# A change to a kernel

A Trainium2 kernel in raw Bass. Each change is traced through the code before it is run; then its result is given, and at the end why.

## The inputs

From the reference program:

~~~python
D_MODEL = 1024
BATCH = 1
SEQ = 512
DEPTH = 2
DEC_BATCH = 8
DEC_SEQ = 16
PAST_LEN = 1024
CHUNK = 64
HEAD_DIM = 64
H_RET = 6
H_SWA = 6
KV_SWA = 2
G_SWA = H_SWA // KV_SWA
H_CA = 4
MIX_WIDTH = (H_RET + H_SWA + H_CA) * HEAD_DIM
SWA_WINDOW = 128
SWA_PREV_CHUNKS = SWA_WINDOW // CHUNK
SWA_ROWS = SWA_PREV_CHUNKS * CHUNK
CA_PREV_CHUNKS = 8
CA_ROWS = CA_PREV_CHUNKS * CHUNK
REL_CLIP = 128
N_REL = 2 * REL_CLIP + 1
D_FF = 2816
CONV_W = 3
EPS = 1e-6
ROPE_BASE = 10000.0
NEG_INF = -1e30
SPLIT_HEADS = (H_RET, H_RET, H_RET, H_RET, H_SWA, KV_SWA, KV_SWA, H_CA, H_CA, H_CA)
SPLIT_SIZES = tuple(h * HEAD_DIM for h in SPLIT_HEADS)
IN_COLS = sum(SPLIT_SIZES)
kernel_name = "hybrid_streaming_encoder_step"
_drawn_inputs = setup_inputs
def setup_inputs(seed: int = 0) -> dict:
    key = jax.random.key(seed)
    ks = jax.random.split(key, 24)
    f32 = jnp.float32
    def nrm(k, shape, scale):
        return jax.random.normal(k, shape, f32) * scale
    swa_rows = min(SWA_ROWS, PAST_LEN)
    ca_rows = min(CA_ROWS, PAST_LEN)
    return {
        "x_prompt": nrm(ks[0], (BATCH, SEQ, D_MODEL), 1.0),
        "x_sample": nrm(ks[1], (DEC_BATCH, DEC_SEQ, D_MODEL), 1.0),
        "cache_swa_k": nrm(ks[2], (DEPTH, DEC_BATCH, swa_rows, KV_SWA, HEAD_DIM), 1.0),
        "cache_swa_v": nrm(ks[3], (DEPTH, DEC_BATCH, swa_rows, KV_SWA, HEAD_DIM), 1.0),
        "cache_ca_k": nrm(ks[4], (DEPTH, DEC_BATCH, ca_rows, H_CA, HEAD_DIM), 1.0),
        "cache_ca_v": nrm(ks[5], (DEPTH, DEC_BATCH, ca_rows, H_CA, HEAD_DIM), 1.0),
        "state_ret": nrm(ks[6], (DEPTH, DEC_BATCH, H_RET, HEAD_DIM, HEAD_DIM), 1.0),
        "state_ffn_conv": nrm(ks[7], (DEPTH, DEC_BATCH, CONV_W - 1, D_FF), 1.0),
        "w_in": nrm(ks[8], (DEPTH, D_MODEL, IN_COLS), D_MODEL ** -0.5),
        "w_out": nrm(ks[9], (DEPTH, MIX_WIDTH, D_MODEL), MIX_WIDTH ** -0.5),
        "attn_sinks": nrm(ks[10], (DEPTH, H_SWA), 0.5),
        "rel_bias_table": nrm(ks[11], (DEPTH, N_REL, H_CA), 0.1),
        "norm_mix": 1.0 + nrm(ks[12], (DEPTH, D_MODEL), 0.01),
        "norm_ffn": 1.0 + nrm(ks[13], (DEPTH, D_MODEL), 0.01),
        "w_gate": nrm(ks[14], (DEPTH, D_MODEL, D_FF), D_MODEL ** -0.5),
        "w_up": nrm(ks[15], (DEPTH, D_MODEL, D_FF), D_MODEL ** -0.5),
        "conv_w": nrm(ks[16], (DEPTH, CONV_W, D_FF), CONV_W ** -0.5),
        "conv_b": nrm(ks[17], (DEPTH, D_FF), 0.01),
        "w_down": nrm(ks[18], (DEPTH, D_FF, D_MODEL), D_FF ** -0.5),
        "norm_final": 1.0 + nrm(ks[19], (D_MODEL,), 0.01),
    }
def setup_inputs(seed=0):
    import zlib
    import numpy as np
    out = dict(_drawn_inputs(seed))
    spreads = {}
    factors = {'attn_sinks': 64.0,
     'rel_bias_table': 4.815,
     'norm_mix': 3.362,
     'norm_ffn': 4.892,
     'conv_b': 7.32,
     'norm_final': 32.353}
    for name, (base, spread) in spreads.items():
        noise = np.random.default_rng([zlib.crc32(name.encode()), seed]).standard_normal(out[name].shape)
        drawn = base * np.exp(spread * noise) if base else spread * noise
        out[name] = jnp.asarray(drawn.astype(out[name].dtype))
    for name, factor in factors.items():
        out[name] = (out[name] * factor).astype(out[name].dtype)
    return out
~~~

## The kernel

This version passes the check below. Parts that the changes do not touch are left out, as marked.

~~~python
import concourse.bass as bass
from concourse import mybir
from contextlib import ExitStack
F32 = mybir.dt.float32
F32R = mybir.dt.float32r
ALU = mybir.AluOpType
ACT = mybir.ActivationFunctionType
AX = mybir.AxisListType
DEPTH, D_MODEL, D_FF, HEAD_DIM = 2, 1024, 2816, 64
SEQ, STREAMS, STEP = 512, 8, 16
P = 128
PROMPT_BLOCKS = SEQ // P
# ... lines 13 to 102 left out
    def wait(self, engine, layer, key):
        engine.wait_ge(self.sem, layer * len(self.keys) + self.place[key])
def build(nc, x_in, consts, w_in, w_out, w_gu, w_down, gains, gain_final, conv_par, sinks, sinks_rows, rel, rel_rows,
# ... lines 106 to 108 left out
    with ctx:
# ... lines 110 to 187 left out
        TAB = sb("TAB", [P, H_CA, CA_CACHE])
        MS = sb("MS", [P, 5, P])
        CO = sb("CO", [P, 4, P])
        with ExitStack() as under:
            QC = sb("QC", [P, STREAMS, 2, 2 * STEP], scope=under)
            ZC = sb("ZC", [P, 4, P], scope=under)
            QS = sb("QS", [P, STREAMS, SWA_ROWS], scope=under)
            PROBS = sb("PROBS", [P, 2, CA_CACHE + STEP], scope=under)
            TURNED = sb("TURNED", [P, 2, 640], scope=under)
        QKT = sb("QKT", [P, 6, FRAMES])
        PSUM = ctx.enter_context(nc.psum_tensor("PSUM", [P, 8, 512], F32))
        def const(name):
            return CONST[:, _C[name][0]:_C[name][1]]
        IDENT, ONES = const("ident"), const("ones")
        WINDOW = const("window")
        raw_loaded = [sem(f"raw_loaded{s}") for s in range(2)]
        hi_ready = [sem(f"hi_ready{s}") for s in range(2)]
        lo_ready = [sem(f"lo_ready{s}") for s in range(2)]
        unit_used = [sem(f"unit_used{s}") for s in range(2)]
        const_loaded, once_loaded, gain_loaded = sem("const_loaded"), sem("once_loaded"), sem("gain_loaded")
        SP_X, ACT_X = (4, 5, 6, 7), (1, 2, 3)
        x_loaded = [sem(f"x_loaded{k}") for k in range(KT)]
        sinks_loaded = sem("sinks_loaded")
        ONCE = 16 * 2
        turned_loaded = sem("turned_loaded")
        states_loaded, rel_loaded, rel_rows_loaded = sem("states_loaded"), sem("rel_loaded"), sem("rel_rows_loaded")
        swa_loaded, swa_values_loaded = sem("swa_loaded"), sem("swa_values_loaded")
        cak_loaded = [sem(f"cak_loaded{s}") for s in range(2)]
        cav_loaded = [sem(f"cav_loaded{s}") for s in range(2)]
        hist_loaded = sem("hist_loaded")
        copied, attention_stored, tails_stored, y_stored = (sem("copied"), sem("attention_stored"),
                                                            sem("tails_stored"), sem("y_stored"))
        STORES = 4
        state_stored = sem("state_stored")
        NORMS = ("mix", "ffn")
        squares_step = signal("squares_step", [(n, k) for n in NORMS for k in range(2 * KT - 1)])
        column_sums = signal("column_sums", NORMS)
        head_raw, head_hi, head_lo = sem("head_raw"), sem("head_hi"), sem("head_lo")
        head_frames_hi, head_frames_lo = sem("head_frames_hi"), sem("head_frames_lo")
        HEAD_FRAMES, HEAD_WIDTH = slice(0, HALF_PROMPT), GROUP_WIDTH[0]
        head_zeros, head_square, head_added = sem("head_zeros"), sem("head_square"), sem("head_added")
        root_ready = signal("root_ready", NORMS)
        rstd_ready = signal("rstd_ready", ("mix columns", "mix", "ffn"))
        normed_hi = signal("normed_hi", [(n, k) for n in NORMS for k in range(KT)])
        normed_lo = signal("normed_lo", [(n, k) for n in NORMS for k in range(KT)])
        residual = sem("residual")
        RESIDUALS = KT * (1 + FFN_HALVES)
        grouped = signal("grouped", [(g, b) for g in range(GROUPS) for b in range(SAMPLE)])
        token_ready = signal("token_ready", [(g, b) for g in range(GROUPS) for b in range(BLOCKS)])
        in_copied = signal("in_copied", range(FEATURES))
        turned = signal("turned", range(BLOCKS))
        qk_ready = signal("qk_ready", range(BLOCKS))
        rotary_step = signal("rotary_step", [(b, s) for b in range(BLOCKS) for s in range(5)])
        zeroed = signal("zeroed", ["retention", "queries", "swa queries", "new rows"])
        jobs, taker = [], {}
        def job(key, engine):
            jobs.append(key)
            taker[key] = engine
        def score_jobs(unit):
            kind, i = unit
            if kind == "swa":
                return [("swa scores", i, kv, g) for g in (0, 2) for kv in range(KV_SWA)]
            if kind == "ca":
                return [("ca scores", i, h) for h in range(H_CA if i else 2)]
            if kind == "swa sample":
                return [("swas scores", a) for a in range(3)]
            return [("cas scores", i, a) for a in range(2)]
        def turn_jobs(unit):
            kind, i = unit
            if kind == "swa":
                return [("swa turn", i, g) for g in range(G_SWA)]
            if kind == "ca":
                return [("ca turn", i, h) for h in range(H_CA if i else 1)]
            if kind == "swa sample":
                return [("swas turn", a) for a in range(4)]
            return [("cas turn", i, a) for a in range(2)]
        def out_jobs(unit):
            kind, i = unit
            if kind == "swa sample":
                return [("swas out", a) for a in range(2)]
# ... lines 268 to 275 stand in the diff
        for u in ATT_UNITS[:2]:
            for k in score_jobs(u):
                job(k, "dve")
        for n in range(-1, len(ATT_UNITS)):
            for u in ATT_UNITS[n + 1:n + 2]:
                for k in turn_jobs(u):
                    job(k, "act")
            for u in ATT_UNITS[n + 3:n + 4]:
                for k in score_jobs(u):
                    job(k, "act" if u[0] == "swa sample" else "dve")
            for u in ATT_UNITS[n + 1:n + 2]:
                for k in repeat_jobs(u):
                    job(k, "act")
            if n == len(ATT_UNITS) - 1:
                for b in range(BLOCKS):
                    job(("mix", b), "dve")
            for u in ATT_UNITS[max(n, 0):n + 1]:
                for k in out_jobs(u):
                    job(k, "dve")
            if n == CAS_BACK:
                job(("cas back",), "dve")
        MIXED_PARTS = [("swa", 0), ("swa", 1), ("sample", 0), ("ca", 0), ("ca", 1)]
        REPEATED = [u for u in ATT_UNITS if repeat_jobs(u)]
        order = {k: n for n, k in enumerate(jobs)}
        FIRST_BANK = (OUT_BANK - len(jobs)) % 8
        att_done = signal("att_done", jobs)
        out_dve = signal("out_dve", [k for k in jobs if taker[k] == "dve"])
        out_act = signal("out_act", [k for k in jobs if taker[k] == "act"])
        mixed_hi = signal("mixed_hi", list(range(BLOCKS)) + MIXED_PARTS)
        mixed_lo = signal("mixed_lo", MIXED_PARTS)
        RET_STEPS = [[("scores", 0)]]
        for b in range(PROMPT_BLOCKS):
            RET_STEPS.append([("state", b), ("out", b), ("scores", b + 1)])
        RET_STEPS += [[("out", SAMPLE), ("sample state", 0)], [("sample state", 1), ("sample state", 2)], []]
        def ret_slots(b):
            return slice(RET_OUT, RET_OUT + 3) if b < SAMPLE else slice(RET_Q, RET_Q + 3)
        RET_JOBS = [k for step in RET_STEPS for k in step]
        RET_BANK = {"scores": 4, "state": 2, "out": 3}
        SAMPLE_STATE_BANK = (2, 6, 7)
        ret_done = signal("ret_done", RET_JOBS)
        ret_dve = signal("ret_dve", [("scores", 0)] + [k for b in range(PROMPT_BLOCKS)
                                                       for k in (("state", b), ("scores", b + 1))]
                         + [("sample state", a) for a in range(3)])
        ret_act = signal("ret_act", [("out", b) for b in range(BLOCKS)])
        def ret_bank(key):
            kind, i = key
            if kind == "scores":
                return PSUM[:, 4:6, 0:384]
            return PSUM[:, SAMPLE_STATE_BANK[i] if kind == "sample state" else RET_BANK[kind], :]
        def taken(key):
            return {"dve": out_dve, "act": out_act}[taker[key]]
        def bank(key, width=512):
            return PSUM[:, (order[key] + FIRST_BANK) % 8, 0:width]
        sinks_negated = sem("sinks_negated")
        def score_parts(u):
            return 2 if u[0] == "swa" or u[0] == "ca" and u[1] else 1
        row_max = signal("row_max", [(u, part) for u in ATT_UNITS if u[0] != "swa" for part in range(score_parts(u))])
        shift_ready = signal("shift_ready", [(u, part) for u in ATT_UNITS if u[0].startswith("swa")
                                             for part in range(score_parts(u))])
        EXPS = {"swa": H_SWA, "ca": H_CA, "swa sample": 0, "ca sample": 3}
        exp_done = signal("exp_done", [(u, h) for u in ATT_UNITS for h in range(EXPS[u[0]])])
        sink_diff = signal("sink_diff", [u for u in ATT_UNITS if u[0] == "swa"])
        sink_exp = signal("sink_exp", [u for u in ATT_UNITS if u[0].startswith("swa")])
        denominator = signal("denominator", [u for u in ATT_UNITS if u[0] != "ca"])
        inverse = signal("inverse", ATT_UNITS)
        inverted = signal("inverted", REPEATED)
        probs_scaled = signal("probs_scaled", [u for u in ATT_UNITS if u[0] == "swa sample"])
        state_sum = signal("state_sum", list(range(PROMPT_BLOCKS)) + [("s", a) for a in range(3)])
        ret_stat = signal("ret_stat", [(b, s) for b in range(BLOCKS) for s in range(5)]
                          + ["variance", "inverse"])
        ret_scaled, ret_gated = signal("ret_scaled", ["scaled"]), signal("ret_gated", ["gated"])
        ret_root = signal("ret_root", ["root"])
        states_zeroed = signal("states_zeroed", ["states"])
        window_added = signal("window_added", ["window"])
        spread_q = signal("spread_q", ["queries"])
        spread_k = signal("spread_k", range(H_RET))
        queries_spread = signal("queries_spread", ["ca", "swa"])
        pool_passed, sync_passed = sem("pool_passed"), sem("sync_passed")
        pads_zeroed, hist_placed = sem("pads_zeroed"), sem("hist_placed")
        gate_copied = sem("gate_copied")
# ... lines 356 to 377 left out
        def product_wait(engine, l, n, extra=0):
# ... lines 379 to 493 left out
        def mixed_part(x, part):
            kind, pair = part
# ... lines 496 to 500 left out
        def mixed_source(part):
            kind, pair = part
# ... lines 503 to 521 left out
        def _(sp):
# ... lines 523 to 536 left out
            for l in range(DEPTH):
# ... lines 538 to 557 left out
                def load_keys(r):
                    att_done.wait(sp, l, ("cas scores", r - 1, 1))
                    for b2 in range(2):
                        sp.dma_start(CAK[:, b2, :, :], ca_kt[l, 2 * r + b2]).then_inc(cak_loaded[b2], 16)
                def load_values(r):
                    att_done.wait(sp, l, ("cas out", r - 1))
# ... lines 564 to 610 left out
        def _(pool):
# ... lines 612 to 656 left out
            for l in range(DEPTH):
# ... lines 658 to 684 left out
                att_done.wait(pool, l, ("cas out", 3))
# ... lines 686 to 761 left out
        def _(act):
# ... lines 763 to 807 left out
            def exps(l, u):
# ... lines 809 to 819 left out
                elif kind == "ca":
# ... lines 821 to 852 left out
            def take_turns(l, u):
                kind, i = u
                for m, k in enumerate(turn_jobs(u)):
# ... lines 856 to 860 left out
                    elif kind == "ca":
# ... lines 862 to 864 left out
                        src, dst = bank(k, 4 * SWA_ROWS), PTS[:, 4 * SWA_ROWS * m:4 * SWA_ROWS * (m + 1)]
                    else:
                        w = P if m else 512
                        src, dst = bank(k, w), TURNED[:, i % 2, 512 * m:512 * m + w]
                    out_act.done(nc.scalar.activation(dst, src, ACT.Copy), k)
            def take_repeat(l, u):
                for k in repeat_jobs(u):
                    n = G_SWA if u[0] == "swa" else H_CA // 2
                    att_done.wait(act, l, k)
                    out_act.done(nc.scalar.activation(repeated(u)[:, 0:n, :], bank(k, P * n)
                                                      .rearrange("p (s n) -> p s n", s=n), ACT.Copy), k)
            act.dma_start(GAIN[:, :, :, :], gains).then_inc(gain_loaded, 16)
            act.dma_start(X[:, 0, :], x_in[:, 0, :]).then_inc(x_loaded[0], 16)
            for k in ACT_X:
                act.dma_start(X[:, k, :], x_in[:, k, :]).then_inc(x_loaded[k], 16)
            act.wait_ge(head_zeros, 1)
            nc.scalar.activation(MEAN[:, 0:1], MS[:, 0, 0:1], ACT.Copy)
            def head_squares(tiles):
                for k in tiles:
                    act.wait_ge(x_loaded[k], 16)
                    nc.scalar.activation(F[:, k, :], X[:, k, :], ACT.Square).then_inc(head_square, 1)
            act.wait_ge(head_raw, 16)
            nc.scalar.activation(WH[:, 0, 0:HEAD_WIDTH], RAW[:, 0, 0:HEAD_WIDTH], ACT.Copy).then_inc(head_hi, 1)
            act.wait_ge(gain_loaded, 16)
            act.wait_ge(x_loaded[0], 16)
            gain = GAIN[:, 0, 0, 0:1]
            nc.scalar.activation(XNH[:, 0, HEAD_FRAMES], X[:, 0, HEAD_FRAMES], ACT.Copy, scale=gain).then_inc(head_frames_hi, 1)
            normed_hi.done(nc.scalar.activation(XNH[:, 0, HEAD_FRAMES.stop:], X[:, 0, HEAD_FRAMES.stop:], ACT.Copy, scale=gain),
                           ("mix", 0))
            act.wait_ge(raw_loaded[0], 16)
            nc.scalar.activation(WH[:, 0, HEAD_WIDTH:], RAW[:, 0, HEAD_WIDTH:], ACT.Copy).then_inc(hi_ready[0], 1)
            norm_hi(0, "mix", 0, KT, [1])
            hi(0, 1)
            norm_hi(0, "mix", 0, KT, range(2, 4))
            head_squares(range(3))
            norm_hi(0, "mix", 0, KT, range(4, KT))
            act.dma_start(CONST[:, :], consts).then_inc(const_loaded, 16)
            head_squares(range(3, 5))
            act.dma_start(SINK[:, :, :], bass.AP(tensor=sinks.tensor, offset=sinks.offset,
                                                 ap=[[0, P], [1, DEPTH * H_SWA]])).then_inc(sinks_loaded, 16)
            act.dma_start(SINKR[0:SWA_ROWS, :], sinks_rows).then_inc(sinks_loaded, 16)
            act.dma_start(GAINF[:, :], gain_final).then_inc(once_loaded, 16)
            act.dma_start(CONVP[:, :, :, :], conv_par).then_inc(once_loaded, 16)
            for l in range(DEPTH):
                for n in range(2, IN_UNITS):
                    hi(l, n, width=unit_width(n))
                    if l == 0 and n == 2:
                        head_squares(range(5, KT - 1))
                    if n == 4:
                        act.wait_ge(const_loaded, 16)
                        norm(l, "mix")
                        rstd_ready.wait(act, l, "mix columns")
                    for g in range(GROUPS):
                        if n == GROUP_UNIT[g] + KT // SLABS:
                            take_group(l, g)
                    f = n - 2 - FEATURE_UNIT
                    if n == FEATURE_UNIT + 1:
                        take_qk(l, 0)
                    if 1 <= f <= BLOCKS:
                        take_retention(l, f - 1)
                    if 0 <= f < PROMPT_BLOCKS:
                        take_qk(l, f + 1)
                for u in ATT_UNITS[:2]:
                    exps(l, u)
                ret_stat.wait(act, l, "variance")
                ret_root.done(nc.scalar.activation(VAR[:, :, :], VAR[:, :, :], ACT.Sqrt), "root")
                for n, u in enumerate(ATT_UNITS):
                    take_turns(l, u)
                    if n and n + 1 != SWA_SAMPLE:
                        for v in ATT_UNITS[n + 1:n + 2]:
                            exps(l, v)
                    if n + 2 == SWA_SAMPLE:
                        exps(l, ATT_UNITS[n + 2])
                    take_repeat(l, u)
                    if n == OUT_WEIGHTS:
                        for m in range(2):
                            hi(l, OUT_UNIT + m)
                for b in range(BLOCKS):
                    att_done.wait(act, l, ("mix", b))
                    src = bank(("mix", b), 3 * P).rearrange("p (t n) -> p t n", t=3)
# ... lines 945 to 951 stand in the diff
                act.wait_ge(once_loaded, ONCE)
                for m in range(2, KT + 1):
                    hi(l, OUT_UNIT + m)
                    if m > 2:
                        norm_hi(l, "ffn", 1, l * RESIDUALS + 2 * KT, [m - 3])
                product_wait(act, l, OUT_UNIT + KT - 1)
                norm_hi(l, "ffn", 1, l * RESIDUALS + 2 * KT, range(EARLY, KT))
                hi(l, FFN_UNIT + 1)
                norm(l, "ffn")
                def block_round(t, name):
                    if name[0] == "a":
                        act.wait_ge(quarters_loaded[t % 2], quarters_count(l, t))
                    else:
                        act.wait_ge(sum_done, sum_count(l, t, name))
                    g, q, h = run_index(t, name), ring_slot(t, name), t // FF_HALF
                    if g >= RING:
                        act.wait_ge(block_used, block_count(l, t, name) - RING)
                    elif q < RING - 1:
                        n = (DOWN_UNIT, KT - 1) if h else (FFN_UNIT, PLAIN - 1)
                        product_wait(act, l, n[0] + q // 2, n[1])
                    elif h:
                        act.wait_ge(block_used, slot_left(l, 0, (q,)))
                    nc.scalar.activation(block_slot(t, name)[0], block_source(t, name), ACT.Copy).then_inc(block_hi, 1)
                def frame_round(name):
                    step = {"b11": 3, "b12": 3, "b21": KT - 1, "b22": KT - 1}.get(name, name)
                    act.wait_ge(frame_step, frame_count(l, step, FRAME_STEPS))
                    if name[0] == "t":
                        product_wait(act, l, FFN_UNIT + 1, PLAIN - 1)
                    out = B12H[:, :, :] if name == "b12" else frame_part(name)[0]
                    nc.scalar.activation(out, frame_source(name), ACT.Copy).then_inc(frame_hi, 1)
                def tap(t):
                    n = l * FF_TILES + t
                    act.wait_ge(hist_placed, n + 1)
                    act.wait_ge(product_done, CREDIT + 2 * n)
                    act.wait_ge(gate_copied, CREDIT + 2 * n + 2)
                    nc.scalar.activation(CT[:, :], GP[:, 2:], ACT.Copy, scale=conv_par_of(l, t)(2)).then_inc(tap_done, 1)
                def gelu(t):
                    act.wait_ge(conv_step, CREDIT + 2 * (l * FF_TILES + t) + 2)
                    nc.scalar.activation(CT[:, :], CT[:, :], ACT.Gelu_apprx_tanh, bias=conv_par_of(l, t)(3))\
                        .then_inc(gelu_done, 1)
                def y_round(t):
                    if t == FF_HALF:
                        product_wait(act, l, DOWN_UNIT + 1, KT - 1)
                    act.wait_ge(product_done, CREDIT + 2 * (l * FF_TILES + t) + 2)
                    nc.scalar.activation(YH[:, t % FF_HALF, :], YT[:, :], ACT.Copy).then_inc(y_hi, 1)
                def take_first(t):
                    act.wait_ge(block_used, block_count(l, t, "a11"))
                    act.wait_ge(folded, 4 * folded_before(l, t))
                    act.wait_ge(up_copied, CREDIT + l * FF_TILES + PLAIN)
                    nc.scalar.activation(RS[:, 0:HALF], block_bank("a11"), ACT.Copy).then_inc(first_taken, 1)
                def take_gate_rows(t):
                    n = l * FF_TILES + t
                    act.wait_ge(block_used, block_count(l, t, "a22"))
                    act.wait_ge(conv_step, CREDIT + 2 * n)
                    act.wait_ge(tails_kept, CREDIT + 2 * n)
                    for a in range(2):
                        for out, src in zip(gate_rows(a), gate_parts(a, PSUM[:, a, 0:HALF])):
                            last = nc.scalar.activation(out, src, ACT.Copy)
                        last.then_inc(gate_copied, 1)
                def take_up_rows(t):
                    n = l * FF_TILES + t
                    act.wait_ge(block_used, block_count(l, t, "a12"))
                    act.wait_ge(product_done, CREDIT + 2 * n)
                    act.wait_ge(up_copied, CREDIT + n)
                    nc.scalar.activation(halves(UT[:, :]), PSUM[:, 2:4, 0:HALF], ACT.Copy).then_inc(up_copied, 1)
                def down_round(j, h, m):
                    if m == 0:
                        act.wait_ge(block_used, slot_left(l, h, (2 * j, 2 * j + 1)))
                    if m and h == FFN_HALVES - 1 and l == DEPTH - 1:
                        n = DOWN_UNIT + j
                        act.wait_ge(raw_loaded[n % 2], 16 * unit_use(l, n, FFN_EXTRA + m) + 16)
                        act.wait_ge(block_used, block_count(l, *LAYER_BLOCKS[-1]))
                        nc.scalar.activation(kept_weights(m, j)[0], RAW[:, n % 2, 0:DOWN_SPLIT[j] * P], ACT.Copy)\
                            .then_inc(hi_ready[n % 2], 1)
                        return
                    hi(l, DOWN_UNIT + j, h * FFN_EXTRA + m, DOWN_SPLIT[j] * P)
                hi(l, FFN_UNIT + 2, 0)
                tap(0)
                hi(l, FFN_UNIT + 3, 0)
                gelu(0)
# ... lines 1032 to 1132 left out
        def _(dve):
# ... lines 1134 to 1161 left out
            def take(l, key, instruction):
                return out_dve.done(instruction, key)
# ... lines 1164 to 1281 left out
            def place_ca_queries(l):
# ... lines 1283 to 1288 left out
                queries_spread.done(last, "ca")
# ... lines 1290 to 1300 left out
            def take_scores(l, u):
                kind, i = u
                if kind == "swa":
                    count, w0 = swa_keys(i)
                    scores = PS[:, :].rearrange("p (h n) -> p h n", h=H_SWA)[:, :, w0:]
                    for part, (g, first, end) in enumerate(((0, 0, 4), (2, 4, 6))):
# ... lines 1307 to 1315 left out
                        out_dve.wait(dve, l, k)
                        shift = small(u, "shift", 6)[:, first:end]
                        shift_ready.done(nc.vector.scalar_tensor_tensor(
                            out=shift, in0=shift, scalar=-1.0, in1=NSINK[:, bass.ds(l, 1), first:end]
                            .rearrange("p a h -> p (a h)"), op0=ALU.mult, op1=ALU.min), (u, part))
# ... lines 1321 to 1324 left out
                elif kind == "ca":
# ... lines 1326 to 1328 left out
                    for h, k in enumerate(score_jobs(u)):
# ... lines 1330 to 1335 left out
                        if h % 2:
                            first, end = (h - 1, h + 1) if i else (0, H_CA)
                            shift = small(u, "shift", 4)[:, first:end]
                            out_dve.wait(dve, l, k)
# ... lines 1340 to 1352 left out
                else:
                    p, top = sample_probs(i), small(u, "shift", 8)
                    for a, k in enumerate(score_jobs(u)):
                        att_done.wait(dve, l, k)
                        cols = slice(CA_CACHE, CA_WIDTH) if a else slice(0, CA_CACHE)
                        if a:
                            out_dve.wait(dve, l, score_jobs(u)[0])
                        take(l, k, biased_scores(p[:, cols], bank(k, STEP if a else CA_CACHE), STAB[:, cols],
                                                 top[:, 1 + a:2 + a], top[:, 1:2] if a else LOWEST))
                    out_dve.wait(dve, l, score_jobs(u)[-1])
                    row_max.done(nc.vector.tensor_scalar(top[:, 0:1], top[:, 2:3], -1.0, None, ALU.mult), (u, 0))
            def finish_probs(l, u):
# ... lines 1365 to 1373 left out
                if u in REPEATED[3:]:
                    out_dve.wait(dve, l, out_jobs(REPEATED[REPEATED.index(u) - 3])[0])
# ... lines 1376 to 1381 left out
                elif kind == "ca":
# ... lines 1383 to 1403 left out
            def take_out(l, u):
                kind, i = u
                for a, k in enumerate(out_jobs(u)):
                    att_done.wait(dve, l, k)
                    if kind in ("swa", "ca"):
# ... lines 1409 to 1446 left out
            for l in range(DEPTH):
# ... lines 1448 to 1470 left out
                for n, u in enumerate(ATT_UNITS):
# ... lines 1472 to 1491 left out
                    if n == CAS_BACK:
                        att_done.wait(dve, l, ("cas back",))
                        for h2 in range(2):
                            rows = slice(64 * h2, 64 * h2 + 64)
                            src = bank(("cas back",)).rearrange("p (b a h t) -> p h a b t", b=STREAMS, a=2, h=2)[rows, h2]
                            last = nc.vector.tensor_copy(MS[rows, 3:5, :].rearrange("p a (b t) -> p a b t", t=STEP), src)
                        take(l, ("cas back",), last)
                for part in MIXED_PARTS:
                    mixed_hi.wait(dve, l, part)
                    mixed_lo.done(nc.vector.tensor_tensor(mixed_part(XNL, part), mixed_source(part),
                                                          mixed_part(XNH, part).bitcast(F32), ALU.subtract), part)
# ... lines 1503 to 1794 left out
        def _(pe):
# ... lines 1796 to 1977 left out
            def scores(l, u):
# ... lines 1979 to 1994 left out
                for a, key in enumerate(score_jobs(u)):
                    free_bank(l, key)
                    if kind == "ca":
# ... lines 1998 to 2011 left out
                    else:
                        for b2 in range(2):
                            b = 2 * i + b2
                            if a == 0:
                                queries_spread.wait(pe, l, "ca")
# ... lines 2017 to 2023 left out
            def turns(l, u):
                kind, i = u
                for a, key in enumerate(turn_jobs(u)):
# ... lines 2027 to 2034 left out
                    elif kind == "ca":
# ... lines 2036 to 2059 left out
            def outs(l, u):
                kind, i = u
                for a, key in enumerate(out_jobs(u)):
# ... lines 2063 to 2070 left out
                                probs = PTS[:, :].rearrange("p (g n) -> p g n", g=G_SWA)[:, :, 256 * kv + P * kb:][:, :, 0:P]
                                last = mm(bank(key, G_SWA * P)[rows].rearrange("p (g n) -> p g n", g=G_SWA),
                                          T[:, i - 1 + kb, SWA_V, rows], probs, start=kb == first, stop=kb == 1)
                    elif kind == "ca":
                        for pair in range(H_CA // 2):
                            for kb in range(i + 1):
                                for a2 in range(2):
                                    rows = slice(64 * a2, 64 * a2 + 64)
                                    c = P * ((i + 1) * (2 * pair + a2) + kb)
                                    last = mm(bank(key)[rows, P * pair:P * pair + P], T[:, kb, CA_V + pair, rows],
                                              ca_turned(i)[:, c:c + P], start=kb == 0, stop=kb == i)
                    elif kind == "swa sample":
                        pe.wait_ge(swa_values_loaded, 16 * (l + 1))
                        first = SWA_ROWS * (STREAMS + 4 * a)
                        mm(bank(key, 4 * SWA_ROWS), T[:, SAMPLE, SWA_V, :], PTS[:, first:first + 4 * SWA_ROWS], stop=False)
                        for b in range(4 * a, 4 * a + 4):
                            last = mm(bank(key)[:, SWA_ROWS * (b - 4 * a):SWA_ROWS * (b - 4 * a + 1)], SWV[:, b, :],
                                      PTS[:, SWA_ROWS * b:SWA_ROWS * (b + 1)], start=False, stop=b == 4 * a + 3)
                    else:
                        for b2 in range(2):
                            pe.wait_ge(cav_loaded[b2], 16 * (4 * l + i + 1))
                        for tb in range(5):
                            for b2 in range(2):
                                for pair in range(2):
                                    r0 = 32 * (2 * b2 + pair)
                                    c = P * tb + r0
                                    v = (CAV[:, b2, tb, P * pair:P * (pair + 1)] if tb < 4
                                         else T[:, SAMPLE, CA_V + pair, :])
                                    last = mm(bank(key, P)[r0:r0 + 32], TURNED[:, i % 2, c:c + 32], v, start=tb == 0, stop=tb == 4)
                    att_done.done(last, key)
            def turn_retention(l):
                ret_gated.wait(pe, l, "gated")
                for b in range(BLOCKS):
                    key = ("mix", b)
                    free_bank(l, key)
                    for c in range(3):
                        last = nc.tensor.transpose(bank(key)[:, P * c:P * c + P], T[:, b, ret_slots(b).start + c, :], IDENT)
                    att_done.done(last, key)
            for s in unit_used:
                nc.tensor.sem_inc(s, CREDIT)
            pe.wait_ge(head_zeros, 1)
            for _ in range(3):
                nc.tensor.matmul(PSUM[:, 6, :], MS[:, 0, :], MS[:, 0:4, :].rearrange("p a n -> p (a n)"), start=True, stop=True)
            for l in range(DEPTH):
                for g in range(GROUPS):
                    for kk in range(KT // SLABS):
                        token_products(l, g, kk, (lambda k: normed_lo.wait(pe, l, ("mix", k))) if g == 0 else None,
                                       sums=g == 0 and kk == 3)
                turn(l, 0)
                token_ready.wait(pe, l, (VALUES, 2))
                for f in range(FEATURES):
                    for e in range(f):
                        if FEATURE_BANK[e] == FEATURE_BANK[f] and FEATURE_BANK[f] not in FEATURE_BANK[e + 1:f]:
                            in_copied.wait(pe, l, e)
                    if FEATURE_BANK[f] == 6:
                        qk_ready.wait(pe, l, SAMPLE)
                    product(l, FEATURE_UNIT + f, mixed, FEATURE_BANK[f])
                    retention_step(l, f)
                ret_dve.wait(pe, l, ("sample state", 2))
                turns(l, ATT_UNITS[0])
                in_copied.wait(pe, l, FEATURES - 1)
                scores(l, ATT_UNITS[2])
                for n, u in enumerate(ATT_UNITS):
                    for v in ATT_UNITS[n + 1:n + 2]:
                        turns(l, v)
                    for v in ATT_UNITS[n + 3:n + 4]:
                        scores(l, v)
                    for v in ATT_UNITS[n + 1:n + 2]:
                        repeats(l, v)
                    if n == len(ATT_UNITS) - 1:
                        turn_retention(l)
                    outs(l, u)
                    if n == CAS_BACK:
                        free_bank(l, ("cas back",))
                        out_dve.wait(pe, l, ("cas out", 3))
                        for i in range(4):
                            last = nc.tensor.transpose(bank(("cas back",))[:, P * i:P * (i + 1)], CO[:, i, :], IDENT)
                        att_done.done(last, ("cas back",))
                def first_out_product():
                    n, (h0, l0) = OUT_UNIT, (WH[:, OUT_UNIT % 2, :], WL[:, OUT_UNIT % 2, :])
                    last_unit = ATT_UNITS[-1]
                    pe.wait_ge(lo_ready[n % 2], CREDIT + unit_use(l, n) + 1)
                    out_act.wait(pe, l, repeat_jobs(last_unit)[0])
                    out_dve.wait(pe, l, out_jobs(ATT_UNITS[-2])[-1])
                    for tiles, high, low in ((range(3), SAMPLE, None), (range(3, 3 + G_SWA), ("sample", 0), ("sample", 0)),
                                             (range(3 + G_SWA, KT), ("ca", 1), ("ca", 1))):
                        mixed_hi.wait(pe, l, high)
                        for x, weights in ((XNH, (h0, l0)), (XNL, (h0,))):
                            if x is XNL and low:
                                mixed_lo.wait(pe, l, low)
                            elif x is XNL:
                                out_dve.wait(pe, l, ("mix", SAMPLE))
                            for k in tiles:
                                for w in weights:
                                    for a in range(2):
                                        last = nc.tensor.matmul(PSUM[:, OUT_BANK + a, 0:HALF], w[:, P * k:P * (k + 1)],
                                                                x[:, k, HALF * a:HALF * (a + 1)],
                                                                start=k == 0 and x is XNH and w is h0,
                                                                stop=k == KT - 1 and x is XNL)
                    last.then_inc(unit_used[n % 2], 1)
                first_out_product()
                for m in range(1, KT):
                    if m >= 2:
                        pe.wait_ge(residual, l * RESIDUALS + KT + m - 1)
                    product(l, OUT_UNIT + m, mixed, OUT_BANK + 2 * (m % 2))
                def gate(f, ready=None):
                    pe.wait_ge(gate_copied, CREDIT + 2 * (l * FF_TILES + f))
                    product(l, FFN_UNIT, normed_ffn, 0, f, ready=ready)
                def up(f):
                    pe.wait_ge(up_copied, CREDIT + l * FF_TILES + f)
                    product(l, FFN_UNIT + 1, normed_ffn, 2, f)
                def block_product(t, name, moving, out, start, stop):
                    pe.wait_ge(block_lo, block_count(l, t, name))
                    if t <= PLAIN + 2:
                        pe.wait_ge(frame_lo, frame_count(l, moving, FRAME_PARTS))
                    wh, wl = block_slot(t, name)
                    for k in range(KT // 2):
                        xh, xl = frame_tile(moving, k)
                        for p, (w, x) in enumerate(((wh, xh), (wh, xl), (wl, xh))):
                            last = nc.tensor.matmul(out, w[:, P * k:P * (k + 1)], x,
                                                    start=start and k == 0 and p == 0,
                                                    stop=stop and k == KT // 2 - 1 and p == 2)
                    return last
                def folded_block(t, name):
                    block_product(t, name, MOVING[name], block_bank(name), True, True).then_inc(block_used, 1)
                def direct_block(t, name, first_bank):
                    block_product(t, name, f"b{name[2]}1", PSUM[:, first_bank, 0:HALF], name[2] == "1", name[2] == "2")
                    block_product(t, name, f"b{name[2]}2", PSUM[:, first_bank + 1, 0:HALF], name[2] == "1", name[2] == "2")\
                        .then_inc(block_used, 1)
                def gate_and_up(t):
                    n, i, taken = l * FF_TILES + t, folded_before(l, t), 4 * (folded_before(l, t) - 1)
                    behind_direct = t - 1 in DIRECT or t == PLAIN
                    if behind_direct:
                        pe.wait_ge(gate_copied, CREDIT + 2 * n)
                    if i:
                        pe.wait_ge(first_taken, i)
                    if t == FF_HALF:
                        pe.wait_ge(residual, l * RESIDUALS + 3 * KT - 1)
                    if t in DIRECT:
                        if i:
                            pe.wait_ge(folded, taken + 1)
                        direct_block(t, "a21", 0)
                        direct_block(t, "a22", 0)
                        if behind_direct:
                            pe.wait_ge(up_copied, CREDIT + n)
                        if i:
                            pe.wait_ge(folded, taken + 3)
                        direct_block(t, "a11", 2)
                        direct_block(t, "a12", 2)
                        return
                    folded_block(t, "a11")
                    if i:
                        pe.wait_ge(folded, taken + 1)
                    folded_block(t, "s2")
                    if behind_direct:
                        pe.wait_ge(up_copied, CREDIT + n)
                    if i:
                        pe.wait_ge(folded, taken + 3)
                    if t == FF_HALF:
                        pe.wait_ge(residual, l * RESIDUALS + 3 * KT)
                    folded_block(t, "s1")
                    folded_block(t, "s3")
                    if i:
                        pe.wait_ge(folded, taken + 4)
                    folded_block(t, "a12")
                    pe.wait_ge(gate_copied, CREDIT + 2 * n)
                    folded_block(t, "a22")
# ... lines 2238 to 2346 left out
    L, S = DEPTH, STREAMS
# ... lines 2348 to 2444 left out
~~~

## The check

Each version is built for the chip and then run in the instruction-level simulator with its race detector on. The run must end, and the outputs must be finite and agree with the reference within bounds. A version can fail by a data race, a semaphore race, a deadlock, NaN or inf, wrong values, a read of memory that it has not written, or a refusal by the build. The simulator fills memory that was never written with NaN and refuses most reads of bytes that still belong to an earlier tile. The race detector takes semaphore waits and drains, with what follows from them, as order. Queue order serves between TensorE's matmuls and transposes, except in the row-tile case below; on another engine it does not order a compute instruction's write after an earlier compute instruction's read, whatever the distance. It also counts as data races, when nothing orders them, two engines on one PSUM bank and 32-partition quadrant, reads included; two matmuls from different row tiles of one tiling mode into one bank and quadrant; and two Pool instructions in which different Q7 cores both read or both write the same 16 partitions, the cores being counted from each operand's start partition. A wait on an engine's compute instruction covers its earlier compute instructions. Most reads of SBUF or PSUM bytes last written under another tensor's name are refused, padding included.

## Change 1, to the kernel above

~~~diff
--- before.py
+++ after.py
@@ -268,8 +268,8 @@
             return [({"swa": "swa out", "ca": "ca out", "ca sample": "cas out"}[kind], i)]
         def repeat_jobs(unit):
             return [("repeat", *unit)] if unit[0] in ("swa", "ca") else []
-        ATT_UNITS = [("ca sample", 0), ("ca", 0), ("ca sample", 1), ("swa", 1), ("ca sample", 2), ("swa", 2), ("ca sample", 3),
-                     ("swa sample", 0), ("ca", 2), ("swa", 3), ("ca", 3), ("swa", 0), ("ca", 1)]
+        ATT_UNITS = [("ca sample", 0), ("ca", 0), ("ca sample", 1), ("swa", 1), ("ca sample", 2), ("swa", 2), ("ca", 2),
+                     ("swa sample", 0), ("ca", 3), ("swa", 3), ("ca sample", 3), ("swa", 0), ("ca", 1)]
         OUT_WEIGHTS = 9
         CAS_BACK = ATT_UNITS.index(("ca sample", 3)) + 2
         SWA_SAMPLE = ATT_UNITS.index(("swa sample", 0))
@@ -945,7 +945,9 @@
                     mixed_hi.done(nc.scalar.activation(mixed_cols(XNH, b, 0, 3), src, ACT.Copy), b)
                 att_done.wait(act, l, out_jobs(ATT_UNITS[-1])[-1])
                 for part in MIXED_PARTS:
-                    if part[0] != "sample":
+                    if part[0] == "sample":
+                        out_dve.wait(act, l, ("cas back",))
+                    else:
                         out_dve.wait(act, l, out_jobs((part[0], 1 if part[0] == "ca" else 0))[0])
                     mixed_hi.done(nc.scalar.activation(mixed_part(XNH, part), mixed_source(part), ACT.Copy), part)
                 act.wait_ge(state_stored, 16 * (l + 1))
~~~

### Trace

1. Hunk 1 reorders `ATT_UNITS`: old places 6, 8, 10 held cas 3, ca 2, ca 3; new places 6, 8, 10 hold ca 2, ca 3, cas 3. It touches the job order, each job's PSUM bank, signal counts, `REPEATED`, and `CAS_BACK`. Hunk 2 makes ACT wait for `("cas back",)` before it reads the "sample" part, instead of skipping any wait.

2. Derived numbers. `CAS_BACK` was 6 + 2 = 8 and becomes 10 + 2 = 12. `SWA_SAMPLE` stays 7. There are 13 units, so n = 12 is the last trip. The count of jobs is unchanged, since each unit's jobs depend only on its kind and i. `REPEATED` swaps swa 3 and ca 3; both stay at places 4 and 5.

3. Does PE still issue in job order? The job loop at n = 12 appends five mix jobs, `("ca out", 1)`, then `("cas back",)`. PE at n = 12 runs `turn_retention(l)`, `outs(l, u)`, then the `CAS_BACK` block. A middle trip, n = 5, gives turns of unit 6, scores of unit 8, repeat of unit 6, out of unit 5 in both. At n = -1, the job list has turns of unit 0 and scores of unit 2, as PE does before its loop. The orders agree.

4. Does the late cas back make a cycle? PE waits `("cas out", 3)`, which DVE takes at n = 10. DVE waits for cas back at n = 12 after its out. ACT's mix loop waits only `att_done` of `("mix", b)`, which PE raises before cas back. ACT then waits for `("cas back",)` before hi of the sample part, and DVE waits for `mixed_hi` of parts only after its unit loop. The first two parts are swa and need `("swa out", 0)`. No printed wait closes a loop.

5. Is the new ACT read of the sample source covered? DVE writes `MS[rows, 3:5, :]` and then signals cas back; ACT now waits on it. Without that wait, the older wait on the last out would no longer imply the copy. This hunk closes that hazard.

6. Banks at the tail. `FIRST_BANK = (OUT_BANK - len(jobs)) % 8`, so the job with order len - j sits in bank OUT_BANK - j modulo 8. Before the change the tail was: repeat ca 1 (len-8), swa out 0 (len-7), mix 0 to 4 (len-6 to len-2), ca out 1 (len-1). Banks OUT_BANK and OUT_BANK+1 were then those of repeat ca 1 and swa out 0. These are exactly the two jobs that `first_out_product` waits for: `out_act.wait(pe, l, repeat_jobs(last_unit)[0])` and `out_dve.wait(pe, l, out_jobs(ATT_UNITS[-2])[-1])`.

7. After the change the tail has one more job: repeat ca 1 (len-9, bank OUT_BANK-1), swa out 0 (len-8, bank OUT_BANK), mix 0 (len-7, bank OUT_BANK+1), mix 1 to 4, ca out 1 (len-2), cas back (len-1, bank OUT_BANK-1). The first matmuls, with `a` = 0 and 1, write `PSUM[:, OUT_BANK + a, 0:HALF]` with start set. The one with a = 1 overwrites mix 0's bank.

8. Has mix 0 been fully read by then? ACT reads it for `mixed_hi`, and PE waits `mixed_hi` at SAMPLE, which covers ACT's earlier reads. The job's taker is "dve": `job(("mix", b), "dve")`. DVE's lines for it are left out, but `out_dve.wait(pe, l, ("mix", SAMPLE))` ahead of XNL shows that DVE produces the low part and then frees the bank. That wait stands after the XNH matmuls of tiles 0 to 2, thus after the overwrite.

9. Could another PE wait cover DVE's mix 0 read? `free_bank` of cas back concerns the job eight earlier, repeat ca 1, taken by ACT. The wait for `("cas out", 3)` and for swa out 0 both lie before mix 0 in DVE's signal order. `free_bank` of ca out 1 concerns order len-10. `mixed_hi` comes from ACT, whose mix loop has no printed wait on DVE. `lo_ready` concerns weights prepared from `OUT_WEIGHTS` = 9 on. None orders the DVE read.

10. Remaining places. `product(l, OUT_UNIT + 1, ...)` uses OUT_BANK+2 and +3, now mix 1 and mix 2, after the wait for mix SAMPLE: closed. Pool's wait on `("cas out", 3)` merely comes later. The buffers behind `ca_turned` and `repeated` are left out, so their reuse with ca 3 and swa 3 exchanged remains unjudged.

11. Weighing: waits are satisfiable, so the run reaches the tail of layer 0. There PE writes bank OUT_BANK+1 while DVE's subtraction from mix 0 is unordered with it. The Trainium skill's PSUM page says that a TensorE write and a VectorE read on one bank and quadrant must be kept apart by a semaphore. The forecast is a data race on that bank.

Verdict before the run: it fails with a data race (chance of passing: 5 in 100).

### Result

The version failed with a data race.

~~~text
PsumBankConflict: PSUM bank conflict (core 0): PE WRITE(PSUM) and the earlier DVE READ(PSUM) both use PSUM bank 5, partitions 0-31, and nothing orders them: the earlier instruction is DVE instruction #304 and engine PE is only synchronized with DVE instructions through #303.
Prior Instruction I-4227 : DVE TensorTensor wait:S[mixed_hi]>=1 out=[dt.float32r@XNL_set:[[5120, 128], [640, 3], [1, 128]]] in=[dt.float32@PSUM_set+2560:[[4096, 128], [1, 384]], dt.float32@XNH_set:[[5120, 128], [640, 3], [1, 128]]] op=AluOpType.subtract  update:S[out_dve]++1
Current Instruction I-8917 :  PE Matmult out=[dt.float32@PSUM_set+2560:[[4096, 128], [1, 320]]] in=[dt.float32r@XNH_set+320:[[5120, 128], [1, 320]], dt.float32r@WH_set:[[2048, 128], [1, 128]]] start_tensor_calc=True stop_tensor_calc=False tile_size=(128, 128) tile_position=(0, 0) 
~~~

## Trying a fix

Steps 7 to 9 found this fault. Bank 5 is `OUT_BANK + 1`, now mix 0's. DVE #304 is mix 0's subtraction, which raises `out_dve`; the PE Matmult I-8917 has been synchronized only through #303, because `first_out_product` still names swa out 0 as its last DVE reader.

~~~diff
--- before.py
+++ after.py
@@ -2154,5 +2154,5 @@
                     pe.wait_ge(lo_ready[n % 2], CREDIT + unit_use(l, n) + 1)
                     out_act.wait(pe, l, repeat_jobs(last_unit)[0])
-                    out_dve.wait(pe, l, out_jobs(ATT_UNITS[-2])[-1])
+                    out_dve.wait(pe, l, ("mix", 0))
                     for tiles, high, low in ((range(3), SAMPLE, None), (range(3, 3 + G_SWA), ("sample", 0), ("sample", 0)),
                                              (range(3 + G_SWA, KT), ("ca", 1), ("ca", 1))):
~~~

The count for mix 0 lies after swa out 0 in `out_dve`, so one wait frees both OUT_BANK and OUT_BANK + 1. DVE needs only `mixed_hi` of mix 0 there, and ACT raises it without this product, so no cycle appears. Mix 1 and 2 stay behind the SAMPLE wait, and cas back behind ACT's sample part. The remaining risk is a left-out buffer, such as that of `ca_turned`, reused wrongly after the reorder. Chance of passing: 84 in 100.

The patched version passed the check.

The pass confirms that the tail has no other fault the checker finds; a chip was not tried. The patch cures the race by naming mix 0, the last DVE reader of the two banks, and keeps both hunks. It gives up only the start of `first_out_product` ahead of that subtraction. `out_act.wait(pe, l, repeat_jobs(last_unit)[0])` now guards no bank of this product and could be reviewed. Hunk 2 was not tested alone.

## Why change 1 failed

The Trainium skill's PSUM page gives the rule: a TensorE write and a VectorE read of one bank and quadrant need a semaphore between them. Before the change, the two jobs that `first_out_product` waits for were the holders of the two banks it overwrites first, so these lines were safe. Unguarded, a chip is exposed to a collision or to overwritten source data; that was not run.

The trace in hindsight. Steps 6 to 9 decided it, and they hold. Step 8 inferred the DVE read from the taker and a later wait because its lines are left out, and step 9 set `lo_ready` aside on unseen lines; the message settles both. Step 10 left the reuse of buffers by the exchanged ca 3 and swa 3 open; the pass of the patched version shows no fault there under the checker.

To carry over. When a reorder changes the last jobs of a list whose PSUM banks are counted back from its length, recount which jobs hold the banks that the next phase overwrites, and check that its writes are ordered after every access to those banks by another engine, either by a wait that names the job or by one that covers it.
